# A change to a kernel

A Trainium2 kernel in raw Bass. Each change is traced through the code before it is run; then its result is given, and at the end why.

## The inputs

From the reference program:

~~~python
D_MODEL = 1024
BATCH = 1
SEQ = 256
DEPTH = 1
HEAD_DIM = 64
A_HEADS = 8
DIL_PATTERNS = ((128, 1), (512, 4), (2048, 16))
DIL_BLOCK = 128
B_HEADS = 8
B_KV_HEADS = 2
B_GROUP = B_HEADS // B_KV_HEADS
CMP_LEN = 32
CMP_STRIDE = 16
CMP_HIDDEN = 128
SEL_BLOCK = 64
SEL_TOPN = 16
SEL_Q_CHUNK = 64
CMP_OVERLAP = (1.0, 2.0, 2.0, 2.0, 1.0)
WIN_LEN = 512
WIN_BLOCK = 128
N_BRANCH = 3
REL_BUCKETS = 32
REL_MAX_DIST = 2048
N_HEADS_TOTAL = A_HEADS + B_HEADS
FFN_HIDDEN = ((-(-8 * D_MODEL // 3)) + 255) // 256 * 256
RMS_EPS = 1e-6
A_WIDTH = A_HEADS * HEAD_DIM
B_WIDTH = B_HEADS * HEAD_DIM
KV_WIDTH = B_KV_HEADS * HEAD_DIM
GATE_WIDTH = B_HEADS * N_BRANCH
IN_SPLITS = (A_WIDTH, A_WIDTH, A_WIDTH, B_WIDTH, KV_WIDTH, KV_WIDTH, KV_WIDTH, KV_WIDTH, KV_WIDTH, KV_WIDTH, GATE_WIDTH)
IN_WIDTH = sum(IN_SPLITS)
SCALE = HEAD_DIM ** -0.5
DEPTH_2 = 2
GRID_W = 64
CTX_LEN = 256
ATT_HEADS = 8
ATT_HEAD_DIM = 64
ATT_QK_DIM = ATT_HEADS * 2 * ATT_HEAD_DIM
Q_BLOCK = 128
def setup_inputs(seed=0):
    out = dict(first_inputs(seed))
    for name, value in second_inputs(seed + 1).items():
        if name != "x":
            out[name + "_2"] = value
    return out
def setup_inputs(seed=0):
    import zlib
    import numpy as np
    out = dict(_drawn_inputs(seed))
    spreads = {}
    factors = {'norm1_g': 6.628,
     'rel_bias': 3.438,
     'cmp_k_b1': 8.0,
     'cmp_v_b1': 8.0,
     'norm2_g': 3.781,
     'norm_f_g': 2.703,
     'norm_mix_g_2': 3.022,
     'conv_b_2': 8.0,
     'ssd_d_2': 8.0,
     'ssd_norm_g_2': 5.019,
     'lambda_q1_2': 3.237,
     'lambda_k1_2': 8.0,
     'lambda_q2_2': 6.235,
     'lambda_k2_2': 7.09,
     'attn_subln_g_2': 6.591}
    for name, (base, spread) in spreads.items():
        noise = np.random.default_rng([zlib.crc32(name.encode()), seed]).standard_normal(out[name].shape)
        drawn = base * np.exp(spread * noise) if base else spread * noise
        out[name] = jnp.asarray(drawn.astype(out[name].dtype))
    for name, factor in factors.items():
        out[name] = (out[name] * factor).astype(out[name].dtype)
    return out
~~~

## The kernel

This version passes the check below. Parts that the changes do not touch are left out, as marked.

~~~python
import math
from contextlib import ExitStack
import numpy as np
import concourse.bass as bass
from concourse import mybir
S = 256
T = 512
D = 1024
P = 128
KC = D // P
HD = 64
NEG = -1.0e30
# ... lines 13 to 20 left out
SSD_X = SSD_Z + DI
SSD_B = SSD_X + DI
SSD_C = SSD_B + 1024
# ... lines 24 to 31 stand in the diff
C_END = 1218
PARAM_ROWS = {
    "norm1_g": (0, 0), "norm2_g": (0, 8), "norm_f_g": (0, 16), "mix0": (0, 24), "mix1": (0, 32),
# ... lines 35 to 40 left out
GEMMS = {"wout1": 8, "ffn1": 2 * FC1, "down1": 8}
# ... lines 42 to 44 left out
SEGMENTS = {"wout1": 1, "down1": 2, "wout20": 2, "f20": 2, "wout21": 1, "f21": 0}
ALONE = {"down1": 2, "wout20": 2, "f20": 2, "wout21": 2, "f21": 2}
NORMS = {"wout1": 0, "down1": 1, "wout20": 2, "f20": 3, "wout21": 4, "f21": 5}
MID = {("ffn1", 8): (0, 2), ("down1", 2): (0, 4), ("wout20", 0): (0, 8), ("f10", 2): (1, 0), ("f10", 5): (1, 2),
       ("f10", 6): (1, 4), ("wout21", 0): (1, 8)}
# ... lines 50 to 62 stand in the diff
QUICK = []
QUICK += [("fu", 0, 0)] + [(x, n, 0) for n in range(1, FC1 // 2) for x in ("fg", "fu")]
DOWN = len(QUICK)
QUICK += [("down1", n, b) for n in range(4) for b in range(3)]
MERGE, WOUT, F1, F2, END = [], [], [], [], []
for _l in range(2):
    MERGE.append(len(QUICK))
    QUICK += [(f"{x}{_l}", p, b) for p in range(4) for x in ("ga", "gs", "so", "ao") if p or x in ("so", "ao")
              for b in range(1 + (x == "so"))]
    WOUT.append(len(QUICK))
# ... lines 73 to 79 left out
LAST_BLOCK = {"so0": 1, "so1": 1, "down1": 2, "f20": 3, "f21": 3}
def layer_of(j):
    return int(j >= MERGE[1])
def quick_keys(j):
    ph, n, b = QUICK[j]
    if ph in ("f20", "f21"):
        pair = [(ph, n, 4 * k + b) for k in range(2)]
    elif ph == "down1":
        pair = [(ph, n, 3 * k + b) for k in range(2)]
    elif ph in ("fg", "fu"):
        pair = [("ffn1", n, 2 * k + (ph == "fu")) for k in range(2)]
    elif ph[:2] in ("f1", "wo"):
        pair = [(ph, n // 2, 2 * (n % 2) + k) for k in range(2)]
    else:
        pair = [("merge", layer_of(j), 2 * n + k, ph[:2] + str(b) * (ph[:2] == "so")) for k in range(2)]
    return pair + [(ph + "sums", n, b, k) for k in range(2)]
# ... lines 96 to 102 left out
def quick_banks(g):
    ph, n, _ = next(QUICK[j] for j in range(len(QUICK)) if quick_group(j) == g)
# ... lines 105 to 112 left out
    elif ph in ("down1", "f20"):
# ... lines 114 to 119 left out
def quick_depth(j):
    return 3 if QUICK[j][0] == "down1" and QUICK[j][2] == 2 else 4
def third_at(j):
    return 2 * P if QUICK[j][0] == "f21" else 0
# ... lines 124 to 133 left out
def tokens_of(j):
    ph, n, b = QUICK[j]
    of = {"ga0": "xn0", "gs0": "xn0", "ga1": "xn1", "gs1": "xn1", "fu": "fg"}.get(ph, ph)
    return of, n if ph in ("ga0", "gs0", "so0", "ao0") else 0, b
TOKEN_SUMS = []
for _j in range(len(QUICK)):
    if tokens_of(_j) not in [_job[:3] for _job in TOKEN_SUMS]:
        TOKEN_SUMS.append((*tokens_of(_j), _j))
def sums_job(j):
    return [job[:3] for job in TOKEN_SUMS].index(tokens_of(j))
def sums_again(k):
    of, n, b, _ = TOKEN_SUMS[k]
    return any(job[0] == of and job[2] == b for job in TOKEN_SUMS[:k])
# ... lines 147 to 168 left out
WIDE = {"A0v": ((0, 1024, P), (P, 2816, 24)), "C": ((0, 2048, S),), "BQ0": ((0, 1536, S),), "BQ1": ((0, 1792, S),),
        "BS": ((0, 2304, S),), "BV": ((0, 2560, S),)}
MIXER = ["A0q", "A0k"] + list(WIDE) + [f"A{_i}{_t}" for _i in (1, 2, 3) for _t in "qkv"]
def state_parts(l):
    parts = []
    for i, ch in enumerate(YORDER[l]):
        for d, order in enumerate((FWD, BWD)):
            if order.index(ch):
                parts.append((i, d, order.index(ch)))
# ... lines 178 to 211 left out
def weight_tiles(a):
# ... lines 213 to 215 left out
    tiles = []
    def col(key, w, at, n=P, k0=0, k1=KC):
        tiles.append((key, [((0, k1 - k0, 0, n), w[:, k0:k1, at:at + n])]))
    def ada(l, u):
        w = chunked(a["ada_w_2"][l])
        for j in range(4):
            tiles.append((("ada", l, u, j), [(None, w[:, 2 * j:2 * j + 2, 512 * u:512 * u + 512])]))
    def pair(where, at):
        if at in where:
# ... lines 225 to 227 left out
    def beside(ph, step):
        if (ph, step) in BESIDE:
            l, u, j = BESIDE[ph, step]
# ... lines 231 to 238 stand in the diff
        else:
            col(x, w1, int(x[1]) * P + 512 * "qkv".index(x[2]))
    half = [a["w_out"][0][512 + 256 * g:768 + 256 * g, :].rearrange("(c p) n -> p c n", p=64) for g in range(2)]
    for i in range(2):
        for t in range(4):
            at = (4 * i + t) * P
            tiles.append((("wout1", i, t), [((0, 4, 0, P), wo[:, 0:4, at:at + P])] +
                          [((4, 4, 0, P, 64 * g), half[g][:, :, at:at + P]) for g in range(2)]))
    pair(GAP, "wout1")
    for i in range(FC1 // 2):
        for n in range(2):
            for k in range(2):
                col(("ffn1", i, 2 * k + n), wu if n else wg, (2 * i + k) * P)
            if i + n:
                tiles += [(key, []) for key in quick_keys(2 * i + n - 1)[2:]]
# ... lines 254 to 264 stand in the diff
        ao, so, wo2 = chunked(a["w_attn_o_2"][l]), chunked(a["w_ssd_o_2"][l]), chunked(a["w_out_2"][l])
        m1, m2 = chunked(a["w_mlp1_2"][l]), chunked(a["w_mlp2_2"][l])
# ... lines 267 to 275 left out
        source = {"ga": (wi, GATE_A), "gs": (wi, GATE_S), "ao": (ao, 0), "so": (so, 0), "wo": (wo2, 0)}
        for i in range(2):
            for x in ("ga", "gs"):
                col(("merge", l, i, x), wi, source[x][1] + i * P)
        for j in range(MERGE[l], F1[l]):
            ph, n, b = QUICK[j]
            x = ph[:2]
            if j == WOUT[l]:
                for t in range(2):
                    col((ph, 0, t), wo2, t * P)
            for k, key in enumerate(quick_keys(j)):
                if k < 2:
# ... lines 288 to 297 stand in the diff
                col((f"f1{l}", i, t), m1, (4 * i + t) * P)
                beside(f"f1{l}", 4 * i + t)
                if t % 2 and i + t > 1:
                    tiles += [(key, []) for key in quick_keys(F1[l] + 2 * i + t // 2 - 1)[2:]]
        for i in range(4):
            for b in range(4):
                for n in (b, 4 + b):
                    col((f"f2{l}", i, n), m2, P * (2 * i + n // 4), P, 8 * b, 8 * b + 8)
                tiles += [(key, []) for key in quick_keys(F2[l] + 4 * i + b)[2:]]
        pair(GAP, f"f2{l}")
    return tiles
def units_diff(layer):
    return [(h, qt, 0 if qt < 2 else S, T if qt < 2 else S) for h in range(8) for qt in range(2 if layer else 4)]
def build(nc, a, out):
# ... lines 312 to 315 left out
    tiles = weight_tiles(a)
    number, full_at, landed = {}, [], [0] * SLOTS
    for n, (key, parts) in enumerate(tiles):
        number[key] = n
        landed[n % SLOTS] += 16 * len(parts)
        full_at.append(landed[n % SLOTS])
# ... lines 322 to 324 left out
    with ctx:
# ... lines 326 to 331 left out
        W = sb("W", [P, SLOTS, KC, P])
        BIG = sb("BIG", [P, 16384])
        TMP = sb("TMP", [P, 12800])
# ... lines 335 to 374 left out
        yz, attT, mT = carve(BIG, (16, T), (KC, T), (KC, T))
        csb, ec, zs = carve(BIG[:, 8192:], (4, 2, 4, P), (4, 4, P), (2, 2, T))
        hid2, = carve(BIG, (FFC, T))
        (tabs, ssq, xs, xc, _, xcd, cbm, btm, mt, H, ysq) = carve(
# ... lines 379 to 388 left out
        def flat_of(v):
            return v.rearrange("p a b -> p (a b)")
        def quarter(at, of=TMP):
            return of[:, at:at + 4 * S].rearrange("p (c n) -> p c n", c=4)
        def eighth(at, of=TMP):
            return of[:, at:at + 4 * P].rearrange("p (c n) -> p c n", c=4)
        kept7 = [TMP[:, 1536 + 1024 * k:2560 + 1024 * k] for k in range(2)]
        piece_at = lambda k: quarter(512 + 1024 * k)
# ... lines 397 to 406 stand in the diff
                  ("down1", 0): [half_at(9, 1), half_at(10, 0), half_at(10, 1)],
                  ("down1", 1): [half_at(3, 0), half_at(3, 1), half_at(0, 1)],
                  ("down1", 2): [half_at(4, 0), half_at(4, 1), half_at(5, 0)]}
        t_pair = [[piece_at(k) for k in of] for of in ((3, 6, 7), (8, 9, 10))]
        tz = [[piece_at(k) for k in of] for of in ((0, 3, 4), (5, 6, 7), (8, 9, 10), (11, 1))]
        tz[3].append(quarter(6 * T, flat_of(xnT[:, :, :])))
        slot_full = [sem(f"slot_full{s}") for s in range(SLOTS)]
        slot_used = [sem(f"slot_used{s}") for s in range(SLOTS)]
# ... lines 415 to 431 left out
        u_sc, u_mx, u_ex, u_pn, u_tp, u_pt, u_pv, u_out = (
            {k: sem(f"{k}_{x}") for k in ("att",)}
# ... lines 434 to 451 left out
        q_s, q_v, q_t, q_p1, q_p2, q_p7, q_rel = (
            sem(f"quick_{x}") for x in ("weights_summed", "weights_summed_by_vector", "tokens_summed", "first_kept", "second", "seventh", "read"))
        g_before, at = {}, 0
        for ph, n in GEMMS.items():
# ... lines 456 to 466 left out
        def job_of(s):
            return JOBS.index(STEPS[s][0])
# ... lines 469 to 477 left out
        def end(eng):
            eng.drain()
            eng.sem_inc(phase_done, 1)
# ... lines 481 to 484 left out
        def made(eng, key):
            n = number[key]
            eng.wait_ge(slot_used[n % SLOTS], n // SLOTS + 1)
        def slot_of(key):
            return W[:, number[key] % SLOTS, :, :]
        def quick_weights(eng, j):
            *pair, k1, k2 = quick_keys(j)
            for key in pair:
                eng.wait_ge(slot_full[number[key] % SLOTS], full_at[number[key]])
            for key in (k1, k2):
                eng.wait_ge(slot_used[number[key] % SLOTS], number[key] // SLOTS)
            return [slot_of(key) for key in (*pair, k1, k2)]
        def quarters(k):
            of, _, b, j = TOKEN_SUMS[k]
            H, K, l = quick_half(j), quick_depth(j), layer_of(j)
            x = {"so": yz, "ao": attT, "wo": mT1 if l else mT, "f2": hid2, "do": hid1}.get(of[:2], xnT)
            at = 8 * b
            if (of, b) in t_half:
                t = [v[:, 0:K, :] for v in t_half[of, b]]
            elif of in ("f20", "f21"):
                t = tz[b]
            else:
                n = k - sums_job(MERGE[0])
# ... lines 508 to 514 stand in the diff
            if ph[:2] == "so":
                return flat((mT, mT1)[layer_of(j)][:, 2 * n:2 * n + 2, :])
            if ph[:2] == "ao":
# ... lines 518 to 520 left out
            return kept7[{"ga": 0, "gs": 1, "wo": n % 2, "f1": (n + 1) % 2, "f2": 1, "do": 1}[ph[:2]]][:, 0:width]
# ... lines 522 to 525 left out
        def wide_tile(key, n=2):
            s = number[key] % SLOTS
# ... lines 528 to 532 left out
        def scaled_until(ph, c, m=0):
# ... lines 534 to 540 left out
        def _(sp):
            for t in range(2):
                sp.dma_start(xin[:, t, :], a["x"][0, t * P:(t + 1) * P, :]).then_inc(in_x[t], 16)
            for n, (key, parts) in enumerate(tiles):
                s = n % SLOTS
                if n >= SLOTS:
                    sp.wait_ge(slot_used[s], n // SLOTS)
                if key in WIDE and n + 1 >= SLOTS:
                    sp.wait_ge(slot_used[s + 1], (n + 1) // SLOTS)
# ... lines 550 to 567 left out
        def _(pool):
# ... lines 569 to 600 left out
            pool.wait_ge(p_done, ends.index("B23") + 1)
# ... lines 602 to 619 left out
            def weights(j):
                if by_vector(j):
                    return
                wa, wb, w1, w2 = quick_weights(pool, j)
                K = quick_depth(j)
# ... lines 625 to 629 left out
                nc.gpsimd.tensor_tensor(w2[:, 0:K, :], wa[:, K:2 * K, :], w1[:, 4:4 + K, :], ALU.subtract).then_inc(q_s, 1)
# ... lines 631 to 633 left out
            for l in range(2):
# ... lines 635 to 660 left out
                for g in range(NG):
# ... lines 662 to 672 left out
                    for t in range(2):
# ... lines 674 to 678 left out
                        nc.gpsimd.tensor_tensor(ssq[:, 0:nt], (ysq[:, 0, 0:nt] if g == 0 else ssq[:, 0:nt]),
                                                ysq[:, t, 0:nt], ALU.add).then_inc(ssd["acc"], 1)
# ... lines 681 to 684 left out
                for j in range(MERGE[l], END[l] + 1):
                    weights(j)
                    if j == MERGE[0] + 5:
# ... lines 688 to 690 left out
                        pool.wait_ge(n_x, scaled_until("down1", KC - 1, 1))
# ... lines 692 to 697 left out
        def _(act):
# ... lines 699 to 701 left out
            def row_copies(l, u):
                n = 6 * l + u // 2
                columns = T
                if (l, u) in SUMMED:
                    act.wait_ge(ada_rowed, SUMMED.index((l, u)) + 1)
# ... lines 707 to 763 left out
            def keep(x):
                act.wait_ge(p_done, ends.index(x) + 1)
# ... lines 766 to 856 left out
            def first_kept(j):
# ... lines 858 to 862 left out
                if QUICK[j][0] in ("fg", "fu") and QUICK[j][1] >= 2:
                    act.wait_ge(g_free, 4 + g_before["ffn1"] + 4 * (QUICK[j][1] - 1))
                H = quick_half(j)
                copy(kept_at(j)[:, 0:H], PS[quick_banks(quick_group(j))[0]][:, 0:H]).then_inc(q_p1, 1)
# ... lines 867 to 1104 left out
        def _(pe):
            mm = nc.tensor.matmul
            def tile(key):
                n = number[key]
                pe.wait_ge(slot_full[n % SLOTS], full_at[n])
                return W[:, n % SLOTS, :, :]
            def give(last, key):
                last.then_inc(slot_used[number[key] % SLOTS], 1)
# ... lines 1113 to 1167 left out
            def first_sums(ph, m):
                def of():
# ... lines 1170 to 1173 left out
                return of
# ... lines 1175 to 1181 left out
            def gap(ph, m, n):
# ... lines 1183 to 1194 left out
                if ph == "down1":
                    mm(PS[6][:, 0:S], ones, flat(diag1), start=True, stop=True).then_inc(r1_ps, 1)
                ada_rows(l, u + 1, range(2, 4))
            def scaled(ph):
# ... lines 1199 to 1206 stand in the diff
            for t in range(2):
                pe.wait_ge(in_x[t], 16)
# ... lines 1209 to 1222 left out
            def free_bank(x):
                n = ends.index(x)
                if n >= 2:
                    evicted(ends[n - 2])
            def piece(x):
# ... lines 1228 to 1268 left out
                    both = wide_tile("BS", 4).rearrange("p (a k n) -> p k a n", a=2, n=S)[:, :, :, P:S]
# ... lines 1270 to 1312 left out
                if x == end_of:
                    pe.drain()
                    pe.sem_inc(p_done, 1)
            def opened(key):
                pe.wait_ge(slot_full[number[key] % SLOTS], full_at[number[key]])
# ... lines 1318 to 1368 left out
            def values(s):
# ... lines 1370 to 1374 left out
                job = job_of(s)
                out = PS[6 + job % 2]
                if job >= 2:
                    pe.wait_ge(s_job, job - 1)
# ... lines 1379 to 1400 left out
            def first_outputs():
                for n, job in enumerate(JOBS):
                    k = int(job[1]) + 4 * (job[0] == "B")
                    pe.wait_ge(s_job, n + 1)
                    for t in range(4):
# ... lines 1406 to 1409 left out
                        w = W[:, number["wout1", 0, t] % SLOTS, :, :]
# ... lines 1411 to 1414 left out
                        yield
# ... lines 1416 to 1418 left out
            for s in range(len(STEPS) + 2):
# ... lines 1420 to 1424 left out
                for _ in range(EARLY.get(s, (0, 0))[0]):
                    next(early)
                if s >= 2:
                    values(s - 2)
                for _ in range(EARLY.get(s, (0, 0))[1]):
                    next(early)
# ... lines 1431 to 1434 left out
            for _ in early:
                pass
            def quick(j):
                ph, n, b = QUICK[j]
                ka, kb, k1, k2 = quick_keys(j)
                w1, w2, wb = slot_of(k1), slot_of(k2), slot_of(kb)
# ... lines 1441 to 1447 stand in the diff
                    for c in range(K):
                        done = mm(PS[bank][:, third + half * H:third + half * H + H], w[:, at + c, :], x[:, c, :],
                                  start=first and opens and c == 0, stop=last and closes and c == K - 1)
                    return done
# ... lines 1452 to 1467 left out
                if ph == "down1" and n == 0:
                    pe.wait_ge(g_free, 4 + g_before["ffn1"] + 2 * min(8 * b + 8, FC1))
# ... lines 1470 to 1472 left out
                seventh(bank_a, 0, wa, 0, b11, opens=True)
                seventh(bank_a, 1, wa, K, b21, closes=True).then_inc(q_p2, 1)
# ... lines 1475 to 1480 left out
                pe.wait_ge(q_t, sums_before(job) + 2)
                give(seventh(bank_d, 0, w1, 4, t2, opens=True, closes=bank_c != bank_d), ka)
                bank_free(2)
                if g == quick_group(MERGE[l]):
# ... lines 1485 to 1491 stand in the diff
                    first_sums(ph, 2 if l else 4)()
                give(seventh(bank_b, 0, w2, 0, b22, closes=True), k2)
# ... lines 1494 to 1498 left out
            for n in range(2):
                product([("ffn1", 0, 2 * n)], PS[5 + n][:, 0:S], x1, ready=None if n else scaled("wout1"))
            ada_columns(*GAP["wout1"])
            for j in range(MERGE[0]):
                quick(j)
                ph, n, b = QUICK[j]
                if ph == "fu" and ("ffn1", n) in MID:
                    sum_rows(*MID["ffn1", n])
                if quick_last(j) and (ph, n) in MID:
                    sum_rows(*MID[ph, n])
            gap("down1", 4, T)
            for l in range(2):
# ... lines 1511 to 1631 left out
                pe.sem_inc(dt_pe, 1)
# ... lines 1633 to 1747 left out
                        w = tile(("merge", l, i, t))
# ... lines 1749 to 1801 left out
                pe.wait_ge(q_rel, 3 * quick_group(WOUT[l] - 2) + 3)
# ... lines 1803 to 1838 left out
        def _(dve):
# ... lines 1840 to 1843 left out
            def adds(l, u):
# ... lines 1845 to 1853 left out
                V.tensor_tensor(modc[:, l, 4 * u:4 * u + 8, 0:m].rearrange("p (u t) m -> p u t m", u=2), columns,
                                prmT[:, 1, 48 * l + 4 * u:48 * l + 4 * u + 8].rearrange("p (u t) -> p u t", u=2)
                                .unsqueeze(3).to_broadcast([P, 2, 4, m]), ALU.add).then_inc(ada_added, 1)
# ... lines 1857 to 1869 left out
            def sums(ph, step):
                if (ph, step) not in BESIDE:
                    return
                l, u, j = BESIDE[ph, step]
                pair = (l, u - u % 2)
                q, n = SUMMED.index(pair), number["ada", l, u, j]
                if q >= 2 and u == pair[1] and j == 0:
                    dve.wait_ge(ada_kept, 6 * SUMMED[q - 2][0] + SUMMED[q - 2][1] // 2 + 1)
                dve.wait_ge(slot_full[n % SLOTS], full_at[n])
                w = wide_slot(n % SLOTS)
                for k in range(2):
                    if j + k:
                        dve.drain()
                    for m in range(conditions(pair)):
                        dst = asum[:, q % 2, conditions(pair) * (u % 2) + m, :]
                        c = cact[:, 2 * j + k, 2 + m:3 + m]
                        if j + k == 0:
                            last = V.tensor_scalar(dst, w[:, 0, :], c, None, ALU.mult)
                        else:
                            last = V.scalar_tensor_tensor(out=dst, in0=w[:, k, :], scalar=c, in1=dst,
                                                          op0=ALU.mult, op1=ALU.add)
                last.then_inc(slot_used[n % SLOTS], 1)
# ... lines 1892 to 1932 left out
            dve.sem_inc(g_free, 4)
# ... lines 1934 to 1942 left out
            for c in range(KC):
# ... lines 1944 to 1946 left out
                if c == 3:
                    dve.wait_ge(in_line, 48)
                    dve.wait_ge(line_ps, 1)
                    V.tensor_tensor(lines_b, PS[7][0:16, 0:LINE], lines_c, ALU.add).then_inc(line_sb, 1)
            def windows(x):
                g = int(x[1])
                dve.wait_ge(*kept_of("pos"))
                dve.wait_ge(p_done, ends.index(x) + 1)
# ... lines 1955 to 2054 left out
            V.tensor_reduce(small[:, 8:12], lamt[:, :, :], AX.X, ALU.add).then_inc(set_s, 1)
# ... lines 2056 to 2059 left out
            for l in range(2):
                init = 0.8 - 0.6 * math.exp(-0.3 * l)
                V.tensor_scalar(small[:, 20 + l:21 + l], small[:, 16 + l:17 + l], init, None, ALU.subtract)
                V.tensor_scalar(small[:, 24 + l:25 + l], prm(f"subln{l}"), 1.0 - init, None, ALU.mult)
            end(dve)
            def last_key(ph, i, n, t):
                return (ph, i, {"down1": 3 * t + 2, "f20": 4 * t + 3, "f21": 4 * t + 3}.get(ph, t))
            def summed(ph, c, n):
# ... lines 2068 to 2072 left out
                last = V.tensor_tensor(ssum[:, 0:n], xnT[:, 0, 0:n] if c == 1 else ssum[:, 0:n], xnT[:, c, 0:n], ALU.add)
                if c == KC - 1 - ALONE.get(ph, 1):
                    last.then_inc(n_acc, 1)
            def residual(ph, times, n, n_tok, gate, l=0):
                wide_sum = T if ph in ("wout1", "down1") else n_tok
                for i in range(times):
                    for t in range(n):
# ... lines 2080 to 2086 left out
                        for m, lo, hi in segments(n_tok):
                            h = hT[:, span(c, 1), lo:hi]
                            ps = (PS[t // 2][:, (t % 2) * S:(t % 2) * S + S] if early else PS[4 + t][:, lo:hi]).unsqueeze(1)
                            if gate is None:
                                last = V.tensor_tensor(h, ps, h, ALU.add)
                            else:
                                last = V.scalar_tensor_tensor(out=h, in0=ps, scalar=modc[:, l, span(c + gate, 1), m:m + 1]
                                                              .rearrange("p a b -> p (a b)"),
                                                              in1=h, op0=ALU.mult, op1=ALU.add)
# ... lines 2096 to 2098 left out
                            V.tensor_scalar(xnT[:, c, S:T], hT[:, c, 0:S], prm("final", k=c), None, ALU.mult)\
                                .then_inc(n_hg, 1)
                        if t == 0:
# ... lines 2102 to 2116 stand in the diff
                dve.drain()
# ... lines 2118 to 2124 stand in the diff
            def used(j):
                made(dve, quick_keys(j)[3])
            def gained(c, m, part, gate, H, l):
                h = hT[:, c, m * H:m * H + H]
                if gate == UNGATED:
                    return V.tensor_tensor(h, part, h, ALU.add)
                return V.scalar_tensor_tensor(out=h, in0=part, scalar=modc[:, l, gate + c, 0 if l else m:1 if l else m + 1],
                                              in1=h, op0=ALU.mult, op1=ALU.add)
            def combined(j, gate=None):
                g, n, H, at, l = quick_group(j), QUICK[j][1], quick_half(j), third_at(j), layer_of(j)
                bank_a, bank_d, bank_c, bank_b = quick_banks(g)
                whole = kept_at(j)
                c11, both, c22 = whole[:, 0:H], whole[:, H:3 * H], whole[:, 3 * H:4 * H]
# ... lines 2138 to 2140 left out
                if bank_d == bank_c:
                    dve.wait_ge(q_p7, j + 1)
                V.tensor_tensor(c22, c11, PS[bank_d][:, 0:H], ALU.add)
                V.tensor_tensor(c11, c11, PS[bank_a][:, H:2 * H], ALU.add).then_inc(q_rel, 1)
                dve.wait_ge(q_p7, j + 1)
                dve.drain()
                V.tensor_tensor(u4u3, c22.unsqueeze(1).to_broadcast([P, 2, H]),
                                PS[bank_c][:, at:at + 2 * H].rearrange("p (a n) -> p a n", a=2), ALU.add)
                dve.drain()
                V.tensor_tensor(c22, both[:, H:2 * H], PS[bank_c][:, at:at + H], ALU.add).then_inc(q_rel, 1)
                if gate is not None:
                    gained(2 * n, 0, c11, gate, H, l)
                    dve.drain()
                    gained(2 * n + 1, 1, c22, gate, H, l)
                used(j)
                dve.drain()
                V.tensor_tensor(both, both, PS[bank_b][:, 0:2 * H], ALU.add).then_inc(q_rel, 1)
                if gate is not None:
                    dve.drain()
                    gained(2 * n, 1, both[:, 0:H], gate, H, l).then_inc(g_free, 1)
                    gained(2 * n + 1, 0, both[:, H:2 * H], gate, H, l).then_inc(g_free, 1)
            def weights_summed(j):
                if not by_vector(j):
                    return
                wa, wb, w1, w2 = quick_weights(dve, j)
                K = quick_depth(j)
                V.tensor_tensor(w1[:, 0:K, :], wb[:, 0:K, :], wb[:, K:2 * K, :], ALU.add)
                dve.drain()
                V.tensor_tensor(wb[:, 0:K, :], wa[:, 0:K, :], wb[:, 0:K, :], ALU.subtract)
                V.tensor_tensor(w1[:, 4:4 + K, :], w1[:, 0:K, :], wa[:, 0:K, :], ALU.subtract)
                dve.drain()
                V.tensor_tensor(w2[:, 0:K, :], wa[:, K:2 * K, :], w1[:, 4:4 + K, :], ALU.subtract).then_inc(q_v, 1)
# ... lines 2173 to 2176 left out
            sums_of_tokens = tokens_summed(0)
            for _ in range(3):
                next(sums_of_tokens)
            made(dve, ("ffn1", 0, 2))
# ... lines 2181 to 2186 stand in the diff
                sums("ffn1", j)
                combined(j)
                if ph == "fu":
                    dve.wait_ge(g_mid, i + 1)
                    dve.drain()
# ... lines 2192 to 2201 stand in the diff
                ph, n, b = QUICK[j]
                if j + 1 < MERGE[0]:
                    weights_summed(j + 1)
                if b == 0 and n:
# ... lines 2206 to 2213 stand in the diff
            mid = FC1
            for l in range(2):
                nt = wide(l)
# ... lines 2217 to 2220 left out
                def conv(g, t):
# ... lines 2222 to 2225 left out
                    for k in (0, 1, 3, 4):
                        lo, hi = max(0, 2 - k), S - max(0, k - 2)
                        last = V.scalar_tensor_tensor(out=acc[:, :, lo:hi], in0=raw[:, :, lo + k - 2:hi + k - 2],
                                                      scalar=tap(l, g, t, k), in1=acc[:, :, lo:hi],
                                                      op0=ALU.mult, op1=ALU.add)
# ... lines 2231 to 2242 left out
                def carried(g, step):
                    R("states", 3 * g + step + 1)
                    ps = PS[6 + step % 2][:, :].rearrange("p (d c) -> p d c", d=2)
                    if step == 0:
                        V.tensor_copy(H[:, :, 0, :], ps).then_inc(ssd["h"], 1)
                        return
                    for d, chunks in enumerate((FWD, BWD)):
                        V.tensor_tensor(H[:, d, step, :].rearrange("p (h e) -> p h e", e=HD),
                                        H[:, d, step - 1, :].rearrange("p (h e) -> p h e", e=HD),
                                        per_head(3, chunks[step], d, g), ALU.mult)
                    dve.drain()
                    V.tensor_tensor(H[:, :, step, :], H[:, :, step, :], ps, ALU.add).then_inc(ssd["h"], 1)
# ... lines 2255 to 2265 left out
                def rope(h):
# ... lines 2267 to 2277 left out
                    V.tensor_tensor(qk[:, h % 2, :, 0:S], qk[:, h % 2, :, 0:S], qkt[:, :, :], ALU.add).then_inc(roped, 1)
# ... lines 2279 to 2315 left out
                V.tensor_tensor(tabs[:, 1, :, :], PS[3][:, 0:256].rearrange("p (c h) -> p c h", c=4), tabs[:, 2, :, :],
                                ALU.subtract).then_inc(dt_dve, 1)
# ... lines 2318 to 2320 left out
                for g in range(NG):
# ... lines 2322 to 2365 left out
                    for t in range(2):
                        R("ychunk", n_ch * (g + 1))
                        y = yz[:, 2 * g + t, 0:nt]
                        V.tensor_tensor(y, y, PS[2 + t][:, 0:nt], ALU.add)
                    dve.drain()
                    for t in range(2):
                        y = yz[:, 2 * g + t, 0:nt]
                        V.tensor_tensor(y, y, zs[:, g % 2, t, 0:nt], ALU.mult).then_inc(ssd["y1"], 1)
                dve.wait_ge(cs_out, 16 * (l + 1))
                name = f"att{l}"
# ... lines 2376 to 2382 stand in the diff
                    V.tensor_scalar(otm[:, qt, h, :], PS[7][:, qt * P:(qt + 1) * P], cola[:, s % 4, 4:5], None, ALU.mult)\
                        .then_inc(u_out["att"], 1)
                for s, (h, qt, k0, nk) in enumerate(us):
# ... lines 2386 to 2397 left out
                    V.scalar_tensor_tensor(out=Pa[:, s % 2, 0, 0:nk], in0=Pa[:, s % 2, 1, 0:nk], scalar=c[:, 6:7],
                                           in1=Pa[:, s % 2, 0, 0:nk], op0=ALU.mult, op1=ALU.add).then_inc(u_pn["att"], 1)
                    if s == 0:
                        dve.wait_ge(ssd_sum, l + 1)
                        V.tensor_scalar(ssq[:, 0:nt], PS[6][:, 0:nt], 1.0 / DI, EPS, ALU.mult, ALU.add).then_inc(ssd_ms, 1)
                    if h < 7 and qt == nq - 1 and l == 1:
# ... lines 2404 to 2410 stand in the diff
                V.tensor_scalar(oss[:, 0:nq, :], oss[:, 0:nq, :], 1.0 / P, EPS, ALU.mult, ALU.add).then_inc(o_ms, 1)
                dve.wait_ge(o_rt, l + 1)
# ... lines 2413 to 2421 left out
                                        PS[2 * (qt % 2) + half][:, :].rearrange("p (h q) -> p h q", h=4),
                                        small[:, 24 + l:25 + l], None, ALU.mult).then_inc(o_kept, 1)
# ... lines 2424 to 2442 stand in the diff
                    if quick_last(j):
                        combined(j)
                    if ph[:2] == "so" and b == 1:
# ... lines 2446 to 2451 left out
                    if ph[:2] == "ao":
# ... lines 2453 to 2455 left out
                        V.tensor_tensor(pair, pair, kept_at(j), ALU.add).then_inc(m_free, 2)
                k = sums_job(WOUT[l])
                dve.drain()
                last_sums_of_wout = tokens_summed(k)
                for _ in range(3):
                    next(last_sums_of_wout)
# ... lines 2462 to 2464 left out
                for t in range(2):
                    made(dve, (wout, 0, t))
                    if t:
                        for _ in last_sums_of_wout:
# ... lines 2469 to 2472 left out
                for j in range(WOUT[l], F1[l]):
# ... lines 2474 to 2496 left out
                for j in range(first1, final + 1):
# ... lines 2498 to 2500 left out
                    if ph == f1:
                        sums(f1, 2 * n)
                        sums(f1, 2 * n + 1)
                        if n % 2 == 0:
                            between(f1, n // 2 - 1)
                    if ph == f1 and n in (13, 15):
                        dve.wait_ge(g_free, 4 + g_before[f1] + 4 * (n - 11))
                        all_summed(k + (n - 13) // 2)
                    if ph == f2 and n == 0 and b < 2:
                        used(first2 - 1)
                        dve.wait_ge(g_free, 4 + g_before[f1] + 8 * (b + 3))
                        all_summed(k + 2 + b)
# ... lines 2513 to 2536 left out
    "attn_subln_g_2", "w_attn_o_2", "w_ssd_o_2", "w_out_2", "norm_mlp_g_2", "w_mlp1_2", "w_mlp2_2", "final_norm_g_2",
]
# ... lines 2539 to 2545 stand in the diff
        aps[name] = nc.dram_tensor(f"in_{name}", value.shape, mybir.dt.from_np(value.dtype), kind="ExternalInput").ap()
    out = nc.dram_tensor("out_0", (1, S, D), mybir.dt.float32, kind="ExternalOutput").ap()
# ... lines 2548 to 2550 left out
~~~

## The check

Each version is built for the chip and then run in the instruction-level simulator with its race detector on. The run must end, and the outputs must be finite and agree with the reference within bounds. A version can fail by a data race, a semaphore race, a deadlock, NaN or inf, wrong values, a read of memory that it has not written, or a refusal by the build. The simulator fills memory that was never written with NaN and refuses most reads of bytes that still belong to an earlier tile.

## Change 1, to the kernel above

~~~diff
--- before.py
+++ after.py
@@ -24,8 +24,7 @@
 SSD_DT = SSD_C + 1024
 GATE_A = SSD_DT + 64
 GATE_S = GATE_A + D
-SLOTS = 12
-SKIPPED = "skipped"
+SLOTS = 14
 LINE = 383
 C_ID, C_UP, C_LO, C_ONE, C_PERM = 0, 128, 256, 384, 512
 C_COS, C_SIN, C_CMP, C_SEL, C_STK = 640, 896, 1152, 1182, 1186
@@ -50,13 +49,18 @@
 def parts_of(pair):
     return [(pair[0], pair[1] + k, j) for k in range(2) for j in range(4)]
 BESIDE = {}
-for _ph, _steps, _parts in (("ffn1", range(1, 17, 2), parts_of((0, 2))), ("ffn1", (17, 19, 21), parts_of((0, 4))[:3]),
-                            ("down1", range(5), parts_of((0, 4))[3:]), ("merge0", range(8), parts_of((0, 8))),
+for _ph, _steps, _parts in (("ffn1", range(1, 17, 2), parts_of((0, 2))), ("ffn1", (17,), parts_of((0, 4))[:1]),
+                            ("down1", range(7), parts_of((0, 4))[1:]), ("merge0", range(8), parts_of((0, 8))),
                             ("f10", range(24), parts_of((1, 0)) + parts_of((1, 2)) + parts_of((1, 4))),
                             ("merge1", range(8), parts_of((1, 8)))):
     for _s, _part in zip(_steps, _parts):
         BESIDE[_ph, _s] = _part
 SUMMED = sorted(MID.values())
+def merge_step(l, ph, n, b):
+    x = ph[:2]
+    if l == 0:
+        return 2 * n + (x == "ao") if x == "ao" or x == "so" and b == 0 else None
+    return 3 * (n - 1) + ("ga", "so", "ao").index(x) if n and x in ("ga", "so", "ao") and b == 0 else None
 def conditions(pair):
     return 1 if pair[0] == 1 and pair[1] >= 4 else 2
 GAP = {"wout1": (0, 0), "down1": (0, 6), "wout20": (0, 10), "f20": (1, 6), "wout21": (1, 10)}
@@ -231,8 +235,6 @@
             w = chunked(a["ada_w_2"][l])
             tiles.append((("ada", l, u, j), [(None, w[:, 2 * j:2 * j + 2, 512 * u:512 * u + 512])]))
     for x in MIXER:
-        if x == "BS":
-            tiles += [((SKIPPED, k), []) for k in range(2)]
         if x in WIDE:
             tiles.append((x, [(("wide", at, n), w1[:, :, col0:col0 + n]) for at, col0, n in WIDE[x]]))
             tiles.append((x + "+", []))
@@ -254,11 +256,10 @@
             beside("ffn1", 2 * i + n)
     for i in range(4):
         for b in range(3):
+            beside("down1", 3 * i + b)
             for k in (b, 3 + b):
                 col(("down1", i, k), wd, P * (2 * i + k // 3), P, 8 * b, min(8 * b + 8, FC1))
             tiles += [(key, []) for key in quick_keys(DOWN + 3 * i + b)[2:]]
-            if b:
-                beside("down1", 2 * i + b - 1)
     pair(GAP, "down1")
     for l in range(2):
         wi = chunked(a["w_in_2"][l])
@@ -288,10 +289,7 @@
                     col(key, source[x][0], source[x][1] + (2 * n + k) * P, P, 8 * b, 8 * b + 8)
                 else:
                     tiles.append((key, []))
-            if x == "so" and b == 0:
-                beside(f"merge{l}", 2 * n)
-            if x == "ao":
-                beside(f"merge{l}", 2 * n + 1)
+            beside(f"merge{l}", merge_step(l, ph, n, b))
         pair(GAP, f"wout2{l}")
         for i in range(8):
             for t in range(4):
@@ -397,10 +395,10 @@
         half_at = lambda k, h: eighth(512 + 1024 * k + 512 * h)
         mT1, = carve(flat_of(mT), (KC, S))
         t_first = [quarter(1024 * k, flat_of(mT)) for k in (1, 2, 3)]
-        t_half = {("so1", 0): [eighth(2048 + 512 * k, flat_of(mT)) for k in range(3)],
-                  ("so1", 1): [half_at(6, 1), half_at(7, 0), half_at(7, 1)],
+        beside_yz = [yz[:, 4 * i:4 * i + 4, S + P * m:S + P * m + P] for i in range(4) for m in range(2)]
+        t_half = {("so1", 0): beside_yz[0:3], ("so1", 1): beside_yz[3:6],
                   ("ao1", 0): [half_at(k, 1) for k in (8, 9, 10)],
-                  ("xn1", 0): [half_at(3, 0), half_at(3, 1), half_at(6, 0)],
+                  ("xn1", 0): beside_yz[6:8] + [eighth(2048, flat_of(mT))],
                   ("wout21", 0): [half_at(k, 0) for k in (8, 9, 10)],
                   ("f11", 0): [half_at(k, 0) for k in (8, 9, 10)],
                   ("fg", 0): [half_at(8, 0), half_at(8, 1), half_at(9, 0)],
@@ -508,7 +506,8 @@
                 t = t_pair[1] if of == "f10" else t_pair[(n - 1) % 2] if n else t_first
             if of == "f21":
                 t = [v.rearrange("p c n -> p (c n)")[:, 0:4 * H].rearrange("p (c n) -> p c n", c=4) for v in t]
-            return (*(x[:, at + K * i:at + K * i + K, H * m:H * m + H] for i in range(2) for m in range(2)), *t)
+            b11, x12, b21, b22 = (x[:, at + K * i:at + K * i + K, H * m:H * m + H] for i in range(2) for m in range(2))
+            return b11, x12, b21, b22, *t, eighth(2560, flat_of(mT)) if of == "xn1" else x12
         def kept_at(j):
             ph, n, _ = QUICK[j]
             width = 4 * quick_half(j)
@@ -1199,8 +1198,6 @@
                 return lambda k: pe.wait_ge(n_x, scaled_until(ph, k))
             def shifted(ph):
                 return lambda k: pe.wait_ge(n_sh, 8 * (NORMS[ph] - 1) + k + 1)
-            for k in range(2):
-                pe.sem_inc(slot_used[number[SKIPPED, k] % SLOTS], 1)
             pe.wait_ge(in_id, 16)
             pe.wait_ge(in_n1, 16)
             nc.tensor.transpose(PS[6][:, 0:8], rows[0:8, 0, :], ident[0:8, 0:8]).then_inc(g1_t, 1)
@@ -1441,7 +1438,7 @@
                 g, first, last = quick_group(j), quick_first(j), quick_last(j)
                 bank_a, bank_d, bank_c, bank_b = quick_banks(g)
                 job = sums_job(j)
-                b11, b12, b21, b22, t1, t2, t4 = quarters(job)
+                b11, _, b21, b22, t1, t2, t4, t3 = quarters(job)
                 H, K, l = quick_half(j), quick_depth(j), layer_of(j)
                 f1 = f"f1{l}"
                 def seventh(bank, half, w, at, x, opens=False, closes=False, third=0):
@@ -1485,7 +1482,7 @@
                     pe.wait_ge(m_sig, 16 * l + 4)
                 give(seventh(bank_c, 0, w1, 0, t1, opens=bank_c != bank_d, third=third_at(j)), k1)
                 pe.wait_ge(q_t, sums_before(job + 1))
-                seventh(bank_c, 1, wb, 0, b12, closes=True, third=third_at(j)).then_inc(q_p7, 1)
+                seventh(bank_c, 1, wb, 0, t3, closes=True, third=third_at(j)).then_inc(q_p7, 1)
                 bank_free(3)
                 give(seventh(bank_b, 1, wb, K, t4, opens=True), kb)
                 if j in (F1[l] - 1, END[l], MERGE[0] - 1):
@@ -2102,15 +2099,15 @@
                             between(ph, i - 1)
                         sums(ph, c)
             def tokens_summed(k):
-                b11, b12, b21, b22, t1, t2, t4 = quarters(k)
+                b11, x12, b21, b22, t1, t2, t4, t3 = quarters(k)
                 if sums_again(k):
-                    V.tensor_tensor(t2, b12, b11, ALU.add).then_inc(q_t, 1)
+                    V.tensor_tensor(t2, x12, b11, ALU.add).then_inc(q_t, 1)
                     dve.drain()
                     V.tensor_tensor(t1, b22, t2, ALU.subtract).then_inc(q_t, 1)
                     yield
                     V.tensor_tensor(t4, b21, t2, ALU.subtract).then_inc(q_t, 1)
                     return
-                V.tensor_tensor(t1, b12, b11, ALU.subtract).then_inc(q_t, 1)
+                V.tensor_tensor(t1, x12, b11, ALU.subtract).then_inc(q_t, 1)
                 dve.drain()
                 yield
                 V.tensor_tensor(t2, b22, t1, ALU.subtract).then_inc(q_t, 1)
@@ -2118,7 +2115,7 @@
                 yield
                 V.tensor_tensor(t4, b21, t2, ALU.subtract).then_inc(q_t, 1)
                 yield
-                V.tensor_tensor(b12, b22, b12, ALU.subtract).then_inc(q_t, 1)
+                V.tensor_tensor(t3, b22, x12, ALU.subtract).then_inc(q_t, 1)
             def all_summed(k):
                 for _ in tokens_summed(k):
                     pass
@@ -2181,6 +2178,12 @@
             for _ in sums_of_tokens:
                 pass
             adds(*GAP["wout1"])
+            def down_sums():
+                for k in (1, 2):
+                    dve.drain()
+                    yield from tokens_summed(k)
+                    yield
+            sums_of_hidden = down_sums()
             for j in range(DOWN):
                 ph, i, _ = QUICK[j]
                 weights_summed(j + 1)
@@ -2192,10 +2195,8 @@
                     gates = kept7[i % 2][:, 0:2 * S]
                     V.tensor_tensor(flat(hid1[:, 2 * i:2 * i + 2, :]), gates, kept_at(j), ALU.mult).then_inc(g_free, 4)
                     between("ffn1", i - 1)
-                    if i in (8, 9):
-                        dve.drain()
-                        all_summed(i - 7)
-            sums("ffn1", DOWN)
+                    for _ in range((i >= 4) + (i == 10)):
+                        next(sums_of_hidden)
             dve.drain()
             all_summed(3)
             for j in range(DOWN, MERGE[0]):
@@ -2206,8 +2207,7 @@
                     summed(ph, 2 * n - 2, T)
                     summed(ph, 2 * n - 1, T)
                     between(ph, n - 1)
-                if b:
-                    sums(ph, 2 * n + b - 1)
+                sums(ph, j - DOWN)
                 if quick_last(j):
                     combined(j, UNGATED)
             normed("down1", T, lambda c, m: acol[:, 0, c, m:m + 1])
@@ -2376,7 +2376,12 @@
                 nq = nt // P
                 us = units[name]
                 job0 = sums_job(MERGE[l])
-                first_token_sums = tokens_summed(job0)
+                early_jobs = [job0] + [job0 + 1, job0 + 3] * l
+                def early_sums():
+                    for k in early_jobs:
+                        yield from tokens_summed(k)
+                        yield
+                first_token_sums = early_sums()
                 def out_of(s):
                     h, qt = us[s][0:2]
                     dve.wait_ge(u_pv["att"], 32 * l + s + 1)
@@ -2404,7 +2409,7 @@
                         rope(h + 1)
                     if s:
                         out_of(s - 1)
-                    if (10 if l else 20) <= s < (14 if l else 24):
+                    if (4 if l else 20) <= s < (16 if l else 24):
                         next(first_token_sums, None)
                 out_of(len(us) - 1)
                 dve.wait_ge(o_sq, 32 * l + len(us))
@@ -2424,19 +2429,19 @@
                 dve.wait_ge(ssd_rt, l + 1)
                 V.reciprocal(ssq[:, 0:nt], ssq[:, 0:nt])
                 dve.drain()
-                for k in (1, 2):
-                    all_summed(job0 + k)
-                sums(f"merge{l}", 0)
+                for k in (job0 + 1, job0 + 2):
+                    if k not in early_jobs:
+                        all_summed(k)
+                if l == 0:
+                    sums("merge0", 0)
                 weights_summed(MERGE[l])
                 for j in range(MERGE[l], WOUT[l]):
                     ph, p, b = QUICK[j]
                     pair = flat((mT, mT1)[l][:, 2 * p:2 * p + 2, :])
-                    if ph[:2] == "so" and b == 0 and p:
-                        sums(f"merge{l}", 2 * p)
-                    if ph[:2] == "ao":
-                        sums(f"merge{l}", 2 * p + 1)
+                    if l or p or ph[:2] == "ao":
+                        sums(f"merge{l}", merge_step(l, ph, p, b))
                     k = sums_job(j) + 1
-                    if k >= job0 + 3 and TOKEN_SUMS[k][3] == j + 1 < WOUT[l]:
+                    if l == 0 and k >= job0 + 3 and TOKEN_SUMS[k][3] == j + 1 < WOUT[l]:
                         used(TOKEN_SUMS[k - 1][3] - 1)
                         all_summed(k)
                     weights_summed(j + 1)
@@ -2539,7 +2544,7 @@
 def kernel(**inputs):
     import concourse.bacc as bacc
     from concourse.bass_utils import run_bass_kernel_spmd
-    nc = bacc.Bacc("TRN2", target_bir_lowering=False, num_devices=1)
+    nc = bacc.Bacc("TRN2", target_bir_lowering=False, num_devices=1, dynamic_dma_scratch_size=8192)
     arrays, aps = {}, {}
     for name, value in [(n, np.ascontiguousarray(inputs[n])) for n in NAMES] + list(constants().items()):
         arrays[f"in_{name}"] = value
~~~

### Trace

1. Hunks in order.
- `SLOTS` goes from 12 to 14, and `SKIPPED` is dropped.
- `BESIDE` is re-dealt: of steps 17, 19 and 21 ffn1 keeps 17 only, down1 gets steps 0..6. `merge_step` is added.
- The skip tiles before BS go.
- down1's `beside` moves before its columns, and merge's uses `merge_step`.
- `t_half` for so1 and xn1 moves to `yz` columns S..T and to `mT`.
- `quarters` returns an eighth item, t3.
- PE loses two increments of `slot_used`, and reads t3.
- `tokens_summed` writes t3.
- Hidden sums are spread over ffn1 by `down_sums`.
- down1's `sums` runs at every j.
- Layer 1 sums three token jobs during attention; `used` and `all_summed` in its merge become layer 0 only.
- `dynamic_dma_scratch_size=8192` is added.

2. Space. W grows by 2 x 8 x 128 x 4 = 8192 bytes per partition. The Trainium skill (SBUF page) gives 16 KiB of descriptor scratch per partition. If the new argument sets bytes per partition, it frees 8192, exactly the growth. The printed DMAs are issued from SP, which uses no SBUF ring. Four semaphores are added; the full count is not printed.

3. Do wide tiles still lie in adjacent slots? The MIXER tiles open the list: A0q 0, A0k 1, A0v 2-3, C 4-5, BQ0 6-7, BQ1 8-9, BS 10-11, BV 12-13. `wide_tile("BS", 4)` spans 10..13, inside 14 slots. Before, the skips put BS at 12, slot 0. Now A1q is tile 14, slot 0, and waits for A0q's use. The removed increments belonged only to the removed tiles.

4. ffn1 and down1 ada tiles. FC1 = 22, so DOWN = 21. Parts (0,2) take steps 1,3,..,15 and (0,4) takes 17 plus down1 0..6: 1 + 7 = 8 parts. `sums("ffn1", j)` meets 17. The removed `sums("ffn1", DOWN)` names step 21, now absent. `sums(ph, j - DOWN)` finishes at step 6, before the row sum at the end of n = 2, step 8.

5. Can down1 deadlock on slots? The weight sums of product j+1 need its last empty tile e free, so tile e-14. Backwards: four tiles of j+1, ada(j+1), four of j, ada(j), four of j-1, then ada(j-1) at e-14. It was given by `sums` in iteration j-1. Loading pair j+1 needs only older tiles, of j-2. No cycle there.

6. Merge steps. Layer 0 gives 2n for so b0 and 2n+1 for ao, as before. Layer 1 gives 3(n-1)+{0,1,2}: 0..8, and step 8 is absent from `BESIDE`, so both sides skip it. `None` is absent too. From p = 2 on, for ga, so and ao, tile a-14 is respectively ada(so0), ada(ao) of the previous p, or gs's k2. The ada tiles are consumed earlier; gs's k2 was used before DVE's `combined` of gs ended. Part 7 falls at so of p = 3, before wout21.

7. `down_sums`. A job has three yields plus the added one: four nexts. i = 4..10 gives seven nexts and i = 10 one more: eight, two jobs. Job 1 starts at i = 4 and reads hidden chunks 0..7, written through i = 3. Job 2 starts at i = 8 and reads 8..15, written through i = 7. Each starts after a drain. The last next stops at the trailing yield, with t3 already issued. `q_t` order is jobs 0,1,2,3, as PE counts. The buffers at TMP 10240..11776 are now written from i = 4; no printed line uses them then.

8. Layer 1 early sums. Three jobs need 12 nexts, and s = 4..15 gives 12 of the 16 units. Job0 and job0+1 overwrite x12 in `yz`; the squares' reads are ended by `dve.wait_ge(ssd_sum, l + 1)` at s = 0. xn1 begins at s = 12. Attention projections may still need xnT, and its t3 goes to mT 2560, so xnT is not altered.

9. Do the new buffers collide? `beside_yz` has 8 views, [P,4,128], columns 256..511. Layer 1 writes `yz[..., 0:nt]` with 256 tokens. Views 0-2, 3-5 and 6-7 are disjoint. mT 2048..3072 lies past mT1 (8 x 256 = 2048), and overlaps zs, last read by DVE before attention. Since ao1 keeps halves of 8,9,10, no buffer is rewritten during layer 1's merge, so the dropped `used` guards nothing. Shapes of t3 match K = 4, H = 128, and PE reads t3 through the same `quarters`.

10. Does the changed order break PE's `q_t` waits? DVE's order in layer 1 is job0, job0+1, job0+3, job0+2, while PE counts `sums_before` in list order. With base B, ao1 (job0+2) waits between B+8 and B+12. xn1 can meet those counts, so `q_t` alone does not order ao1's sums before PE reads them.

11. What else orders ao1? DVE runs `all_summed` for job0+2 before `weights_summed(MERGE[l])` and the weight sums of the next two products. PE takes products in order. If any of the three is by vector, its `q_v` wait covers the sums; a `bank_free` on the so group would too. `by_vector`, the banks and PE's weight waits are left out. The printed lines do not show a free path for PE. xn1's own later waits reach B+13..B+16, after its own twelve increments, so they are safe.

12. t3 in `sums_again`. Layer 0 repeats use x12 after the in-place write, where t3 is x12, so b12 is recovered correctly. xn1 occurs once in layer 1, so its separate t3 is never needed for recovery.

13. Weighing. Slot arithmetic, counts of nexts, buffers and operands close. The riskiest new access is PE's read of ao1's sums under a reordered `q_t`; the in-order weight sums issued after `all_summed` are its likely cover, partly in unprinted lines. If it fails, it fails as a data race. The forecast is a pass.

Verdict before the run: it passes the check (chance of passing: 75 in 100).

### Result

The version failed with a data race.

~~~text
RaceCondition: Single-core race (core 0)
READ(TMP) without proper synchronization with prior op WRITE(TMP) which is DVE instruction #2296, but this READ is only synchronized with DVE instructions through #2293.
Prior Instruction I-20804 : DVE TensorTensor out=[dt.float32@TMP_set+10240:[[12800, 128], [1, 512]]] in=[dt.float32@BIG_set+10368:[[16384, 128], [512, 4], [1, 128]], dt.float32@TMP_set+9216:[[12800, 128], [1, 512]]] op=AluOpType.subtract  update:S[quick_tokens_summed]++1
Current Instruction I-14720 :  PE Matmult wait:S[quick_tokens_summed]>=99 out=[dt.float32@ps_set+1536:[[4096, 128], [1, 128]]] in=[dt.float32@TMP_set+10240:[[12800, 128], [1, 128]], dt.float32@W_set+5632:[[14336, 128], [1, 128]]] start_tensor_calc=True stop_tensor_calc=False tile_size=(128, 128) tile_position=(0, 0) 
~~~

## Trying a fix

Step 10 found it. With B = 89, PE's `>=99` is `sums_before(job) + 2` for ao1, met by xn1's 98 to 101. The unsynchronised `TMP_set+10240` write is ao1's t2, which raises the count to 103. Both ao1 waits are to count past xn1.

~~~diff
--- before.py
+++ after.py
@@ -1440,4 +1440,5 @@
                 job = sums_job(j)
                 b11, _, b21, b22, t1, t2, t4, t3 = quarters(job)
+                late = int(ph == "ao1")
                 H, K, l = quick_half(j), quick_depth(j), layer_of(j)
                 f1 = f"f1{l}"
@@ -1476,5 +1477,5 @@
                     pe.wait_ge(g_free, 4 + g_before[f1] + 2)
                 pe.wait_ge(q_v if by_vector(j) else q_s, weights_made(j))
-                pe.wait_ge(q_t, sums_before(job) + 2)
+                pe.wait_ge(q_t, sums_before(job + late) + 2)
                 give(seventh(bank_d, 0, w1, 4, t2, opens=True, closes=bank_c != bank_d), ka)
                 bank_free(2)
@@ -1482,5 +1483,5 @@
                     pe.wait_ge(m_sig, 16 * l + 4)
                 give(seventh(bank_c, 0, w1, 0, t1, opens=bank_c != bank_d, third=third_at(j)), k1)
-                pe.wait_ge(q_t, sums_before(job + 1))
+                pe.wait_ge(q_t, sums_before(job + 1 + late))
                 seventh(bank_c, 1, wb, 0, t3, closes=True, third=third_at(j)).then_inc(q_p7, 1)
                 bank_free(3)
~~~

The ao1 products now wait for 103 and 105, the counts that ao1's own t2 and t3 reach. xn1 keeps 103 and 105 from list order, above its own 98 to 101. DVE issues all of ao1's sums before the first merge `combined`, so no cycle of waits should arise. The remaining risk is a `q_t` wait in left-out lines, or a second race over the moved `yz` and `mT` buffers. Chance of passing: 82 in 100.

The patched version passed the check.

The run confirms that both ao1 waits, now 103 and 105, cover the sums; the patched version was not run on a chip. This cures the fault: each threshold needs ao1's own increment, and DVE's early order for xn1 stays. xn1's thresholds still follow list order, above its own counts, but PE has already waited for 105 at ao1. No run tested either wait alone; by the counts the second's old 101 is met by xn1's last increment, while ao1's t3 raises the count only to 105, so `q_t` at the old 101 does not itself cover t3.

## Why change 1 failed

The deciding rule comes from the code and the message: a counting wait orders a write only if the count cannot be reached without that write's increment or one ordered after the write. Before change 1, DVE summed ao1 before xn1, so list order and DVE order agreed. A chip could be harmed as well, by a stale t2: the Trainium skill's overview page says engines are ordered only by semaphores and calls unsynchronised access a real hazard.

The trace in hindsight. Step 10 found the fault: "`q_t` alone does not order ao1's sums before PE reads them". Step 11 let it go on the guess that a `q_v` wait, if one of three products is by vector, "covers the sums" or that a `bank_free` does, and step 13 promoted that guess to "likely cover".

Neither was shown to cover ao1. `weights` on the Pool queue sums the weights of any product that is not by vector and signals `q_s`, which says nothing of DVE's token sums. The one wait printed as meant for t2 is the `q_t` wait. Step 10 had the base B; it needed one more line, that PE waits for B+10 while xn1 raises B+9..B+12 and ao1 B+13..B+16. With no other wait shown, the forecast should have been a race. The patched version changes only the two `q_t` thresholds, and passes.

Step 11 also miscounts: xn1 has four increments of its own, B+9..B+12, and twelve is the total of the three early jobs. Its waits are still above B+12.

Step 7 is incomplete: job 2 also writes `half_at(3, 0)`, `half_at(3, 1)` and `half_at(0, 1)` (TMP 3584, 4096 and 1024) from i = 8, and the step names only job 1's places. Nothing in the result turns on that.

To carry over. When a change reorders the jobs that raise one shared counting semaphore, recompute every consumer's threshold in the producer's new order. If another job's increments can reach it, treat the access as a race unless another named wait is shown that can be met only after the write.
